# A change to a kernel

A Trainium2 kernel in raw Bass. Each change is traced through the code before it is run; then its result is given, and at the end why.

## The inputs

From the reference program:

~~~python
D_MODEL = 1024
BATCH = 1
SEQ = 256
DEPTH = 2
DEC_BATCH = 1
DEC_SEQ = 1024
PAST_LEN = 256
GRID_W = 64
N_EVEN = (DEPTH + 1) // 2
N_ODD = DEPTH // 2
A_WIDTH = D_MODEL // 2
A_GROUPS = 4
A_GROUP_DIM = A_WIDTH // A_GROUPS
CHUNK = 128
B_HEADS = 4
B_DK = (D_MODEL // 2) // B_HEADS
B_DV = (D_MODEL // 2) // B_HEADS
RET_CHUNK = 128
ROPE_BASE = 10000.0
ROPE_PAIRS_AXIS = B_DK // 4
POOL_WINDOWS = (2, 4, 8, 16)
POOL_GROUPS = len(POOL_WINDOWS)
POOL_DIM = D_MODEL // POOL_GROUPS
D_FF = 4 * D_MODEL
EPS = 1e-6
QK_W = B_HEADS * B_DK
V_W = B_HEADS * B_DV
IN_SPLITS = (A_WIDTH, 2 * A_WIDTH, 2 * A_WIDTH + QK_W, 2 * A_WIDTH + 2 * QK_W,
             2 * A_WIDTH + 2 * QK_W + V_W, 2 * A_WIDTH + 2 * QK_W + 2 * V_W)
IN_WIDTH = 2 * A_WIDTH + 2 * QK_W + 3 * V_W
OUT_WIDTH = A_WIDTH + V_W
kernel_name = "hybrid_gmlp_retention_pool_diffusion_step"
_drawn_inputs = setup_inputs
def setup_inputs(seed: int = 0) -> dict:
    key = jax.random.key(seed)
    ks = jax.random.split(key, 24)
    f32 = jnp.float32
    nrm = lambda k, shape, s: jax.random.normal(k, shape, f32) * s
    gammas = 1.0 - 2.0 ** (-5.0 - jnp.arange(B_HEADS, dtype=f32))
    decay_base = jnp.log(-jnp.log(gammas))
    return {
        "x_prompt": nrm(ks[0], (BATCH, SEQ, D_MODEL), 1.0),
        "x_sample": nrm(ks[1], (DEC_BATCH, DEC_SEQ, D_MODEL), 1.0),
        "state_ret": nrm(ks[2], (DEC_BATCH, N_EVEN, 2, B_HEADS, B_DK, B_DV), 0.5),
        "c": nrm(ks[3], (DEC_BATCH, D_MODEL), 1.0),
        "c_ctx": nrm(ks[4], (D_MODEL,), 1.0),
        "ada_w": nrm(ks[5], (DEPTH, D_MODEL, 6 * D_MODEL), 0.5 * D_MODEL ** -0.5),
        "ada_b": nrm(ks[6], (DEPTH, 6 * D_MODEL), 0.01),
        "norm_mix": 1.0 + nrm(ks[7], (DEPTH, D_MODEL), 0.05),
        "norm_mlp": 1.0 + nrm(ks[8], (DEPTH, D_MODEL), 0.05),
        "mlp_w1": nrm(ks[9], (DEPTH, D_MODEL, D_FF), D_MODEL ** -0.5),
        "mlp_w2": nrm(ks[10], (DEPTH, D_FF, D_MODEL), D_FF ** -0.5),
        "ev_w_in": nrm(ks[11], (N_EVEN, D_MODEL, IN_WIDTH), D_MODEL ** -0.5),
        "ev_w_s": nrm(ks[12], (N_EVEN, A_GROUPS, CHUNK, CHUNK), CHUNK ** -0.5),
        "ev_b_s": 1.0 + nrm(ks[13], (N_EVEN, A_GROUPS, CHUNK), 0.1),
        "ev_vnorm": 1.0 + nrm(ks[14], (N_EVEN, A_GROUPS, A_GROUP_DIM), 0.05),
        "ev_decay": decay_base[None, None, :] + nrm(ks[15], (N_EVEN, 2, B_HEADS), 0.1),
        "ev_w_out": nrm(ks[16], (N_EVEN, OUT_WIDTH, D_MODEL), OUT_WIDTH ** -0.5),
        "od_w_pool": nrm(ks[17], (N_ODD, POOL_GROUPS, POOL_DIM, POOL_DIM), POOL_DIM ** -0.5),
        "od_pool_scale": 1.0 + nrm(ks[18], (N_ODD, D_MODEL), 0.1),
        "final_norm": 1.0 + nrm(ks[19], (D_MODEL,), 0.05),
    }
def setup_inputs(seed=0):
    import zlib
    import numpy as np
    out = dict(_drawn_inputs(seed))
    spreads = {}
    factors = {'ev_b_s': 3.946,
     'ev_vnorm': 7.988,
     'state_ret': 2.749,
     'norm_mlp': 2.959,
     'od_pool_scale': 3.259}
    for name, (base, spread) in spreads.items():
        noise = np.random.default_rng([zlib.crc32(name.encode()), seed]).standard_normal(out[name].shape)
        drawn = base * np.exp(spread * noise) if base else spread * noise
        out[name] = __import__('jax').numpy.asarray(drawn.astype(out[name].dtype))
    for name, factor in factors.items():
        out[name] = (out[name] * factor).astype(out[name].dtype)
    return out
~~~

## The kernel

This version passes the check below. Parts that the changes do not touch are left out, as marked.

~~~python
import numpy as np
import concourse.bass as bass
from concourse import mybir
F32 = mybir.dt.float32
F32R = mybir.dt.float32r
ALU = mybir.AluOpType
ACT = mybir.ActivationFunctionType
P = 128
D = 1024
DT = D // P
SAMPLE, PROMPT = 1024, 256
T = SAMPLE + PROMPT
NT = T // P
NS = SAMPLE // P
HEADS = 4
HW = HEADS * P
F = 4096
UC = 256
NCH = F // UC
HT = UC // P
NMOD = 6 * DT
EPS = 1e-6
WINDOWS = (2, 4, 8, 16)
PADW = 8
PW = SAMPLE + PROMPT + 4 * PADW
TB = [(0, 512, 1), (512, 512, 1), (1024, 256, 0)]
NTB = len(TB)
GRP = NTB * DT
GRID_W = 64
IN_UNITS = ([("v", i, 512 + i * UC, True) for i in range(2)] + [("q", 0, 1024, False)]
# ... lines 31 to 34 left out
N_IN = len(IN_UNITS)
U_OUT = N_IN
N_OUT = D // UC
U_MLP = [U_OUT + N_OUT, U_OUT + N_OUT + 2 * NCH + 1]
U_POOL = U_MLP[1] - 1
IN_GROUPS = [NT if tok else NTB * HT for _, _, _, tok in IN_UNITS]
IN_CUM = [sum(IN_GROUPS[:i]) for i in range(N_IN + 1)]
ADA_BATCH = NMOD // NCH
ADA_IN_UNITS = {0: 0, 3: 1, 4: 2, 5: 3, 6: 4, 7: 5, 8: 6, 9: 7}
ADA_IN = ADA_BATCH * len(ADA_IN_UNITS)
ADA_L0 = NMOD - 2 * DT
ADA_OUT_TILES = [range(n, min(n + ADA_BATCH, ADA_L0)) for n in range(ADA_IN, ADA_L0, ADA_BATCH)]
BATCHES_IN = len(ADA_IN_UNITS)
BATCHES_L0 = BATCHES_IN + len(ADA_OUT_TILES)
BY_BLOCK = [(t, d) for t in range(NTB) for d in range(DT)]
BY_PAIR = [(t, HT * u + f) for u in range(DT // HT) for t in range(NTB) for f in range(HT)]
NORM_ORDER = [BY_BLOCK, BY_PAIR, BY_BLOCK, BY_PAIR, BY_BLOCK]
def add_numbers(order):
    out, n = {}, 0
    for t, d in order:
        if d == 0:
            out[(t, d)] = None
        else:
            out[(t, d)] = n
            n += 1
    return out
ADDS = [add_numbers(o) for o in NORM_ORDER]
ADDS_PER_NORM = GRP - NTB
RSTEPS = [(s, NS - 1 - s) for s in range(NS)] + [(NS, NS + 1), (NS + 1, NS)]
ADVANCE = [s for s in range(NT) if s != NS - 1]
R_UNITS = {11: range(0, 4), 12: range(4, 7), 13: range(7, 10)}
def advances_before(s):
    return sum(1 for a in ADVANCE if a < s)
def after(eng, sem, n):
    if isinstance(n, int) and n <= 0:
        return
    eng.wait_ge(sem, n)
def build(nc, ctx, x_prompt, x_sample, state_ret, c, c_ctx, ada_w, ada_b, norm_mix, norm_mlp, mlp_w1, mlp_w2,
          ev_w_in, ev_w_s, ev_b_s, ev_vnorm, ev_decay, ev_w_out, od_w_pool, od_pool_scale, final_norm,
          small_const, pos_const, rope_const, y_prompt, y_sample, new_state):
    KB = 1024
    base = (nc.sbuf_base + 31) // 32 * 32
    def at(name, kb, shape, dt=F32):
        return nc.alloc_sbuf_tensor_at(name, shape, dt, offset=base + int(kb * KB))
# ... lines 79 to 81 left out
    X = at("X", A_X, [P, DT, T])
# ... lines 83 to 119 left out
    def small(name, shape):
        n = int(np.prod(shape[1:])) * 4
        t = at(name, off[0], shape)
        off[0] += ((n + 31) // 32 * 32) / KB
        return t
# ... lines 125 to 146 left out
    A_V = off[0]
# ... lines 148 to 155 left out
    S = [[at("SF0", A_AD, [P, HEADS, P]), at("SF1", A_AD + 2, [P, HEADS, P])],
         [at("SB0", A_M + 18, [P, HEADS, P]), at("SB1", A_V + 8, [P, HEADS, P])]]
    assert base + (A_V + 13) * KB <= nc.sbuf_usable_end, (base + (A_V + 13) * KB, nc.sbuf_usable_end)
    bank = [nc.alloc_psum_tensor(f"bank{i}", [P, 512], F32) for i in range(8)]
    ADA_BANK, WS_BANK = bank[7], bank[6]
    ADA_COL0 = 4 * DT
    x_dram = nc.dram_tensor("x_spill", [P, DT, T], F32, kind="Internal").ap()
    a_dram = nc.dram_tensor("a_spill", [2, P, HEADS, T], F32, kind="Internal").ap()
    s_dram = nc.dram_tensor("state_spill", [2, NT, P, HEADS * P], F32, kind="Internal").ap()
    g_dram = nc.dram_tensor("gate_spill", [4, P, NT, UC], F32, kind="Internal").ap()
# ... lines 166 to 175 left out
    def sem(name, n=None):
        return nc.alloc_semaphore(name) if n is None else [nc.alloc_semaphore(f"{name}{i}") for i in range(n)]
# ... lines 178 to 206 left out
    def cols(tb):
        t0, w, _ = TB[tb]
        return slice(t0, t0 + w)
    def pair_pass(out, w_hi_ap, w_lo_ap, m_hi_ap, m_lo_ap, first, last, weights_moving=False):
        if weights_moving:
            terms = ((m_hi_ap, w_hi_ap), (m_hi_ap, w_lo_ap), (m_lo_ap, w_hi_ap))
        else:
            terms = ((w_hi_ap, m_hi_ap), (w_hi_ap, m_lo_ap), (w_lo_ap, m_hi_ap))
        for n, (a, b) in enumerate(terms):
            mm = nc.tensor.matmul(out, a, b, start=first and n == 0, stop=last and n == 2)
        return mm
    X_READY = [(xt_ev, 0), (out_ev, 0), (m2_ev[0], GRP * (NCH - 1)), (pool_ev, 0), (m2_ev[1], GRP * (NCH - 1))]
    TURN = {0: 0, 1: 1, 3: 2}
    def total_bank(q, tb):
        return (bank[6], bank[5], bank[4])[tb] if q in TURN else (bank[6], bank[0], bank[1])[tb]
    def shift(q, d, cond):
        return mod[:, q // 2, 3 * DT * (q % 2) + d, cond:cond + 1]
    def pool_dst(d):
        return 1 + (d // 2) % 2
    def xn_done(tb, d):
        return ((xn_ok, xn_v)[d % 2], 4 * tb + d // 2 + 1)
    def xn_total(q):
        return 0 if q == 0 else GRP // 2 + GRP * (TURN[q] - 1)
    def slot_free(U):
        if U < 2:
            return (ada0_mm, 8)
        if U <= U_OUT + 1:
            return (in_mm, IN_CUM[U - 1])
        if U <= U_MLP[0] + 1:
            return (out_mm, NTB * HT * (U - 2 - U_OUT + 1))
        if U == U_POOL:
            return (m1_mm[0], NTB * HT * NCH)
        if U == U_POOL + 1:
            return (m2_mm[0], GRP * NCH)
        return (pool_mm, GRP)
    block = ctx.enter_context(nc.Block())
    @block.sync
    def _(sp):
        def raw(U, view, split=DT):
            after(sp, w_lo, U)
            sp.dma_start(stage[:, :].rearrange("p (k n) -> p k n", k=split), view).then_inc(w_raw, 16)
        def raw_static(U):
            if U < U_OUT:
                raw(U, win_v[:, :, IN_UNITS[U][2]:IN_UNITS[U][2] + UC])
            elif U < U_MLP[0]:
                raw(U, wout_v[:, :, (U - U_OUT) * UC:(U - U_OUT + 1) * UC])
            elif U == U_POOL:
                raw(U, wpool_v)
            else:
                l = 1 if U > U_POOL else 0
                raw_mlp(l, (U - U_MLP[l]) // 2, (U - U_MLP[l]) % 2)
        def raw_mlp(l, ch, second):
            U = U_MLP[l] + 2 * ch + second
            if second:
                raw(U, w2_v[l][:, bass.ds(ch * HT, HT), :], HT)
            else:
                raw(U, w1_v[l][:, :, bass.ds(ch * UC, UC)])
        def ada_tile(n, l, col):
            after(sp, a_sum, n)
            sp.dma_start(ada_st[:, :, :], ada_v[l][:, :, bass.ds(col, P)]).then_inc(a_raw, 16)
        for tb in range(NTB):
            n0, n1 = TB[tb][0] // P, (TB[tb][0] + TB[tb][1]) // P
            sp.dma_start(xtok[:, n0:n1, :], x_in[tb]).then_inc(x_loaded[tb], 16)
        for i in range(8):
            sp.dma_start(ada0[i][:, :, :], ada_v[0][:, :, i * UC:(i + 1) * UC]).then_inc(ada0_in[i], 16)
        raw_static(0)
        raw_static(1)
        sp.wait_ge(xt_ev, GRP)
        sp.dma_start(x_dram, X[:, :, :]).then_inc(x_spilled, 16)
        def ada_l0(n):
            ada_tile(n, 0, (2 * DT + n) * P)
        for v in range(N_IN):
            is_u = IN_UNITS[v][0] == "u"
            n_ada = ADA_BATCH * ADA_IN_UNITS.get(v, 0)
            if v in ADA_IN_UNITS:
                ada_l0(n_ada)
            if v + 2 <= U_OUT:
                raw_static(v + 2)
            if v == 0:
                sp.wait_ge(h_lo, GRP)
                sp.dma_start(ws_raw[:, :, :], ev_w_s[0].rearrange("g i j -> i g j")).then_inc(ws_in, 16)
                sp.dma_start(bias_b[:, :, :].rearrange("p g i -> p (g i)"),
                             ev_b_s.rearrange("o g i -> o (g i)").to_broadcast([P, 4 * P])).then_inc(ws_in, 16)
            if v in ADA_IN_UNITS and not is_u:
                ada_l0(n_ada + 1)
                ada_l0(n_ada + 2)
            if is_u:
                for tb in range(NTB):
                    if tb > 0:
                        ada_l0(n_ada + tb)
                    for f in range(HT):
                        i = (IN_UNITS[v][1] * NTB + tb) * HT + f
                        g, w = HT * IN_UNITS[v][1] + f, TB[tb][1]
                        sp.wait_ge(a_hi, i + 1)
                        sp.dma_start(a_dram[0][:, g, cols(tb)], gaH[i % 2][:, 0:w].bitcast(F32)).then_inc(a_spilled[i % 2], 16)
                        sp.wait_ge(a_lo, i + 1)
                        sp.dma_start(a_dram[1][:, g, cols(tb)], gaL[i % 2][:, 0:w].bitcast(F32)).then_inc(a_spilled[i % 2], 16)
                if IN_UNITS[v][1] == 1:
                    sp.wait_ge(sp_mm, 2 * NTB * HT)
                    sp.dma_start(rope[:, :, :], rope_const).then_inc(rope_in, 16)
            if v == 8:
                sp.wait_ge(rot_ok, 2 * HEADS)
                sp.dma_start(tab[:, :, :, :].rearrange("p a h i -> p (a h i)"), pos_const).then_inc(pos_in, 16)
            if v == 10:
                sp.wait_ge(a_sum, ADA_IN)
                for d in range(2):
                    sp.dma_start(S[d][0][:, :, :], state_ret[0, 0, d].rearrange("h d e -> d h e")).then_inc(state_in, 16)
            for st in R_UNITS.get(v, ()):
                for d in range(2):
                    n, b = RSTEPS[st][d], st % 2
                    if st == 0:
                        sp.wait_ge(state_in, 32)
                    elif st == NS:
                        sp.wait_ge(zero_ok, d + 1)
                    else:
                        sp.wait_ge(s_ok, 2 * advances_before(st - 1) + d + 1)
                    sp.dma_start(s_dram[d][n], S[d][b][:, :, :].rearrange("p h e -> p (h e)")).then_inc(s_out[b], 16)
        sp.wait_ge(in_mm, IN_CUM[N_IN])
        sp.wait_ge(a_spilled[0], 16 * 2 * NTB * HT)
        sp.wait_ge(a_spilled[1], 16 * 2 * NTB * HT)
        sp.wait_ge(s_ok, 2 * len(ADVANCE))
        for d in range(2):
            sp.dma_start(new_state[0, 0, d].rearrange("h d e -> d h e"), S[d][NT % 2][:, :, :]).then_inc(new_out, 16)
        sp.wait_ge(s_out[0], 16 * NT)
        sp.wait_ge(s_out[1], 16 * NT)
        sp.wait_ge(new_out, 32)
        sp.wait_ge(gate_out, 16 * 4)
        def chunk_loads(k):
            after(sp, gm_f, k - 1)
            after(sp, gm_b, k - 1)
            for d in range(2):
                sp.dma_start(gt[k % 2][:, d, :, :],
                             g_dram[2 * d:2 * d + 2, :, k, :].rearrange("h p n -> p h n")).then_inc(gate_in[k % 2], 16)
            after(sp, y_mm, 2 * (k - 1))
            for d in range(2):
                sp.dma_start(S[d][k % 2][:, :, :].rearrange("p h e -> p (h e)"), s_dram[d][k]).then_inc(s_back[k % 2], 16)
        chunk_loads(0)
        chunk_loads(1)
        sp.dma_start(hH[:, 0:HEADS, :].bitcast(F32), a_dram[0]).then_inc(a_back, 16)
        sp.dma_start(hL[:, 0:HEADS, :].bitcast(F32), a_dram[1]).then_inc(a_back, 16)
        raw_static(U_OUT + 1)
        sp.wait_ge(x_spilled, 16)
        for k in range(2, NT):
            chunk_loads(k)
            for tb in range(2):
                if k == 4 * (tb + 1) + 2:
                    sp.wait_ge(sc_mm, 4 * (tb + 1))
                    sp.wait_ge(qd_ok, 8 * (tb + 1))
                    sp.dma_start(X[:, :, cols(tb)], x_dram[:, :, cols(tb)]).then_inc(x_back, 16)
        if 4 * 2 + 2 >= NT:
            sp.wait_ge(qd_ok, 16)
            sp.dma_start(X[:, :, cols(1)], x_dram[:, :, cols(1)]).then_inc(x_back, 16)
        sp.wait_ge(sc_mm, NT)
        sp.wait_ge(qd_ok, 2 * NT)
        sp.dma_start(X[:, :, cols(2)], x_dram[:, :, cols(2)]).then_inc(x_back, 16)
        sp.wait_ge(y_mm, 2 * NT)
        for u in range(N_OUT):
            tiles = ADA_OUT_TILES[u] if u < len(ADA_OUT_TILES) else []
            for n in tiles[:1]:
                ada_l0(n)
            raw_static(U_OUT + 2 + u)
            for n in tiles[1:]:
                ada_l0(n)
        def mlp0_loads(ch, next0, next1):
            n0 = ADA_L0 + ADA_BATCH * ch
            col = ADA_BATCH * P * ch
            ada_tile(n0, 1, col)
            next0()
            ada_tile(n0 + 1, 1, col + P)
            next1()
            ada_tile(n0 + 2, 1, col + 2 * P)
        with sp.Fori(0, NCH - 1) as ch:
            mlp0_loads(ch, lambda: raw_mlp(0, ch + 1, 0), lambda: raw_mlp(0, ch + 1, 1))
        mlp0_loads(NCH - 1, lambda: raw_static(U_POOL), lambda: raw_static(U_MLP[1]))
        raw_static(U_MLP[1] + 1)
        with sp.Fori(1, NCH) as ch:
            raw_mlp(1, ch, 0)
            raw_mlp(1, ch, 1)
        for n in range(NT):
            sp.wait_ge(yt_eva, n + 1)
            sp.wait_ge(yt_evv, n + 1)
            sp.dma_start(y_out[n], ytok[:, n, :]).then_inc(y_done, 16)
        sp.wait_ge(new_out, 32)
        sp.wait_ge(y_done, 16 * NT)
    @block.scalar
    def _(act):
        def split_hi(U, free, slot):
            act.wait_ge(w_raw, 16 * (U + 1))
            act.wait_ge(*free)
            nc.scalar.activation(ringH[slot][:, :], stage[:, :], ACT.Copy).then_inc(w_hi, 1)
        def split_static(U):
            split_hi(U, slot_free(U), U % 2)
        def square(q, i):
            t, d = NORM_ORDER[q][i]
            add, w = ADDS[q][(t, d)], TB[t][1]
            ready, base_n = X_READY[q]
            act.wait_ge(ready, base_n + i + 1)
            if add is None:
                dst = acc2[q % 2][:, cols(t)]
            else:
                after(act, sum_add, ADDS_PER_NORM * q + add - 1)
                dst = sq_b[add % 2][:, 0:w]
            nc.scalar.activation(dst, X[:, d, cols(t)], ACT.Square).then_inc(sq_ok, 1)
        def rms(q, tb):
            act.wait_ge(sum_mm, NTB * q + tb + 1)
            nc.scalar.activation(acc2[q % 2][:, cols(tb)], total_bank(q, tb)[:, 0:TB[tb][1]], ACT.Sqrt, bias=eps_t[:, :],
                                 scale=1.0 / D).then_inc(rms_ok, 1)
        def apply_hi(q, tb):
            w, cond = TB[tb][1:]
            act.wait_ge(gain_ok, (1, 2, 0, 5)[q])
            for d in range(DT):
                i = GRP * TURN[q] + DT * tb + d
                if q == 0:
                    act.wait_ge(hs_ok, i + 1)
                    nc.scalar.activation(hH[:, d, cols(tb)], hs_b[i % 2][:, 0:w], ACT.Copy).then_inc(h_hi, 1)
                else:
                    act.wait_ge(xn_ok, xn_total(q) + DT * tb + d + 1)
                    nc.scalar.activation(hH[:, d, cols(tb)], xn_b[i % 2][:, 0:w], ACT.Identity,
                                         scale=gain[q][:, d, cond:cond + 1], bias=shift(q, d, cond)).then_inc(h_hi, 1)
        act.dma_start(csm[:, :], small_const).then_inc(const_in, 16)
        vecs = [(0, c_ctx.rearrange("(k p) -> k p", p=P)), (8, c[0].rearrange("(k p) -> k p", p=P)),
                (16, norm_mix.rearrange("l (k p) -> (l k) p", p=P)), (32, norm_mlp.rearrange("l (k p) -> (l k) p", p=P)),
                (48, final_norm.rearrange("(k p) -> k p", p=P)), (56, od_pool_scale[0].rearrange("(k p) -> k p", p=P)),
                (64, ev_vnorm[0])]
        for r, v in vecs:
            act.dma_start(rows[r:r + v.shape[0], :], v).then_inc(const_in, 16)
        act.dma_start(ada_rows[0:2 * NMOD, :], ada_b.rearrange("l (k p) -> (l k) p", p=P)).then_inc(const_in, 16)
        act.dma_start(dec[:, :], ev_decay.rearrange("o a h -> o (a h)").to_broadcast([P, 8])).then_inc(const_in, 16)
        act.wait_ge(const_in, 16 * 10)
        nc.scalar.activation(dec[:, :], dec[:, :], ACT.Exp).then_inc(dec_exp, 1)
        act.wait_ge(dec_neg, 1)
        nc.scalar.activation(kd[:, 0:4], ned[:, 0:4], ACT.Exp, scale=csm[:, P:P + 1]).then_inc(dec_tab, 1)
        nc.scalar.activation(kd[:, 4:8], ned[:, 4:8], ACT.Exp, scale=csm[:, P + 1:P + 2]).then_inc(dec_tab, 1)
        nc.scalar.activation(cd[:, :], ned[:, :], ACT.Exp, scale=float(P)).then_inc(dec_tab, 1)
        act.wait_ge(vec_ev, 1)
        nc.scalar.activation(sc2[:, :, :].rearrange("p k c -> p c k"), vec[:, 0:16].rearrange("p (c k) -> p c k", c=2),
                             ACT.Silu).then_inc(silu_ok, 1)
        act.wait_ge(fill_ok, 2)
        for i in range(GRP):
            square(0, i)
            if i == 2 * DT - 1:
                rms(0, 0)
        rms(0, 1)
        rms(0, 2)
        for b in range(4):
            act.wait_ge(ada0_mm, 2 * (b + 1))
            nc.scalar.activation(mod_rows[0:2, 512 * b:512 * (b + 1)], bank[b][0:2, :], ACT.Copy).then_inc(row_ok, 1)
            if b == 1:
                act.wait_ge(w_raw, 16)
                nc.scalar.activation(ringH[0][:, :], stage[:, :], ACT.Copy).then_inc(w_hi, 1)
        def swap_halves(hd):
            after(act, rot_ok, hd - 1)
            act.wait_ge(in_ev, IN_CUM[IN_UNITS.index(("qk"[hd // HEADS], hd % HEADS // HT, 1024 + P * (hd - hd % HT), False))] + HT + hd % HT + 1)
            for a, b in ((0, P // 2), (P // 2, 0)):
                act.dma_start(swap[hd % 2][a:a + P // 2, :], qk[b:b + P // 2, hd, 0:SAMPLE]).then_inc(swap_in[hd % 2], 16)
        G, gates = 0, 0
        for ui, (kind, half, _, tok) in enumerate(IN_UNITS):
            for g in range(IN_GROUPS[ui]):
                if ui == 0 and g in (0, 4, 8):
                    apply_hi(0, g // 4)
                if ui == 10 and g == 1:
                    act.wait_ge(pos_in, 16)
                    for a in range(4):
                        for h in range(HEADS):
                            e = nc.scalar.activation(tab[:, a, h, :], tab[:, a, h, :], ACT.Exp,
                                                     scale=ned[:, 4 * (a % 2) + h:4 * (a % 2) + h + 1])
                    e.then_inc(tab_exp, 1)
                act.wait_ge(in_mm, G + 1)
                if tok:
                    src = bank[G if ui == 0 and g < 8 else G % 4][:, 0:UC]
                    lo, hi = half * UC, (half + 1) * UC
                    if kind == "v":
                        ev = nc.scalar.activation(vtok[:, g, lo:hi], src, ACT.Gelu_apprx_tanh)
                    elif kind == "val":
                        if half == 0 and g == 0:
                            for s in a_spilled:
                                act.wait_ge(s, 16 * 2 * NTB * HT)
                        ev = nc.scalar.activation(val[:, g, lo:hi], src, ACT.Copy)
                    else:
                        if g == 0:
                            act.wait_ge(rot_ok, 2 * HEADS)
                            after(act, gate_out, 16 * gates)
                        ev = nc.scalar.activation(gate_st[:, g, :], src, ACT.Silu)
                else:
                    tb, f = g // HT, g % HT
                    w = TB[tb][1]
                    src = bank[G % 4][:, 0:w]
                    if kind == "u":
                        i = (half * NTB + tb) * HT + f
                        if i == 0:
                            act.wait_ge(ws_ev, 1)
# ... lines 498 to 552 left out
        def mlp(l, ch, first=False, last=False):
            q = 2 * l + 1
            U = U_MLP[l] + 2 * ch
            n0 = NTB * HT * ch
            def hidden_hi(g):
                act.wait_ge(sqr_ok[l], n0 + g + 1)
                if g == 0:
                    after(act, m2_mm[l], GRP * ch)
                act_ = nc.scalar.activation(midH[:, g % HT, cols(g // HT)], r_b[g % 3][:, 0:TB[g // HT][1]], ACT.Copy)
                act_.then_inc(mid_hi[l], 1)
            if first:
                apply_hi(q, 0)
                apply_hi(q, 1)
            for g in range(NTB * HT):
                if first and g == 2:
                    apply_hi(q, 2)
                act.wait_ge(m1_mm[l], n0 + g + 1)
                after(act, mid_lo[l], n0 + g - 2)
                nc.scalar.activation(r_b[g % 3][:, 0:TB[g // HT][1]], bank[g % 2][:, 0:TB[g // HT][1]],
                                     ACT.Relu).then_inc(relu_ok[l], 1)
                if g == 0:
                    split_hi(U + 1, slot_free(U_MLP[l] + 1) if first else (m2_mm[l], GRP * ch), (U_MLP[l] + 1) % 2)
                if g > 0:
                    hidden_hi(g - 1)
# ... lines 577 to 579 left out
            if last:
# ... lines 581 to 585 left out
                rms(2 * l + 2, 2)
        mlp(0, 0, first=True)
        with act.Fori(1, NCH - 1) as ch:
            mlp(0, ch)
# ... lines 590 to 592 left out
        def pool_hs(d):
            act.wait_ge(pxn, d + 1)
            for p0, t0, w, cond in segs:
                a = prow[d % 2][0][:, p0:p0 + w]
                e = nc.scalar.activation(a, a, ACT.Identity, scale=gain[2][:, d, cond:cond + 1], bias=shift(2, d, cond))
            e.then_inc(ph, 1)
        def pool_hi(d):
            act.wait_ge(pp, d + 1)
            for p0, t0, w, cond in segs:
                e = nc.scalar.activation(hH[:, d, t0:t0 + w], prow[d % 2][pool_dst(d)][:, p0:p0 + w], ACT.Copy)
            e.then_inc(p_hi, 1)
# ... lines 604 to 617 left out
        rms(3, 2)
        mlp(1, 0, first=True)
        with act.Fori(1, NCH - 1) as ch:
            mlp(1, ch)
# ... lines 622 to 626 left out
    def _(pool):
        def split_lo(U, slot=None):
            slot = U % 2 if slot is None else slot
            pool.wait_ge(w_hi, U + 1)
            nc.gpsimd.tensor_tensor(ringL[slot][:, :], stage[:, :], ringH[slot][:, :].bitcast(F32),
                                    ALU.subtract).then_inc(w_lo, 1)
        def add_square(q, i):
            t, d = NORM_ORDER[q][i]
            add = ADDS[q][(t, d)]
            if add is None:
                return
            pool.wait_ge(sq_ok, GRP * q + i + 1)
            after(pool, sum_add, ADDS_PER_NORM * q + add)
            nc.gpsimd.tensor_tensor(acc2[q % 2][:, cols(t)], acc2[q % 2][:, cols(t)], sq_b[add % 2][:, 0:TB[t][1]], ALU.add).then_inc(sum_add, 1)
        def apply_xn(q, tb):
            pool.wait_ge(rstd_ok, NTB * q + tb + 1)
            for d in range(DT):
                i = GRP * TURN[q] + DT * tb + d
                after(pool, h_lo, i - 1)
                nc.gpsimd.tensor_tensor(xn_b[i % 2][:, 0:TB[tb][1]], X[:, d, cols(tb)], acc2[q % 2][:, cols(tb)],
                                        ALU.mult).then_inc(xn_ok, 1)
        def ada_product(n, pr):
            pool.wait_ge(a_raw, 16 * (n + 1))
            pool.wait_ge(silu_ok, 1)
            c0, c1 = (sc2[:, :, i].unsqueeze(2).to_broadcast([P, DT, P]) for i in range(2))
            nc.gpsimd.tensor_tensor(ada_pr[pr][:, :, :], ada_st[:, :, :], c0, ALU.mult).then_inc(a_pr, 1)
            nc.gpsimd.tensor_tensor(ada_st[:, :, :], ada_st[:, :, :], c1, ALU.mult).then_inc(a_pr, 1)
# ... lines 654 to 663 left out
        def rotate_cos(hd):
            pool.wait_ge(rope_in, 16)
            pool.wait_ge(swap_in[hd % 2], 32 * (hd // 2 + 1))
            nc.gpsimd.tensor_tensor(qk[:, hd, 0:SAMPLE], qk[:, hd, 0:SAMPLE], rope[:, 0, :], ALU.mult).then_inc(rot_c, 1)
# ... lines 668 to 717 left out
        for u in range(N_OUT):
# ... lines 719 to 723 left out
            if u < N_OUT - 1:
                split_lo(U_OUT + 2 + u)
        def mlp(l, ch, first=False, last=False):
            if first:
                for tb in range(NTB):
                    apply_xn(2 * l + 1, tb)
            if first:
                pool.wait_ge(h_lo, GRP * (l + 2))
            split_lo(U_MLP[l] + 2 * ch + 1, (U_MLP[l] + 1) % 2)
# ... lines 733 to 739 left out
            if last:
                for i in range(GRP):
                    add_square(2 * l + 2, i)
        mlp(0, 0, first=True)
        with pool.Fori(1, NCH - 1) as ch:
            mlp(0, ch)
# ... lines 746 to 754 left out
        def pool_xn(d):
            after(pool, p_lo, d - 1)
            for p0, t0, w in segs:
                e = nc.gpsimd.tensor_tensor(prow[d % 2][0][:, p0:p0 + w], X[:, d, t0:t0 + w], acc2[0][:, t0:t0 + w], ALU.mult)
            e.then_inc(pxn, 1)
        def pool_lo(d):
            pool.wait_ge(p_hi, d + 1)
            for p0, t0, w in segs:
                e = nc.gpsimd.tensor_tensor(hL[:, d, t0:t0 + w], prow[d % 2][pool_dst(d)][:, p0:p0 + w],
                                            hH[:, d, t0:t0 + w].bitcast(F32), ALU.subtract)
            e.then_inc(p_lo, 1)
# ... lines 766 to 774 left out
        for i in range(6 * (DT // 2 - 1), GRP):
            add_square(3, i)
        mlp(1, 0, first=True)
        with pool.Fori(1, NCH - 1) as ch:
            mlp(1, ch)
        mlp(1, NCH - 1, last=True)
    @block.vector
    def _(dve):
        V = nc.vector
        def rstd(q, tb):
            dve.wait_ge(rms_ok, NTB * q + tb + 1)
            V.reciprocal(acc2[q % 2][:, cols(tb)], acc2[q % 2][:, cols(tb)]).then_inc(rstd_ok, 1)
        def gains(q, dst=None):
            l, m = q // 2, q % 2
            v0 = (32 if m else 16) + DT * l
            V.scalar_tensor_tensor(out=gain[q][:, :, :], in0=mod[:, l, 3 * DT * m + DT:3 * DT * m + 2 * DT, :], scalar=1.0,
                                   in1=vec[:, v0:v0 + DT].unsqueeze(2).to_broadcast([P, DT, 2]),
                                   op0=ALU.add, op1=ALU.mult).then_inc(gain_ok, 1)
        def mods(l, j0, j1, col, nth, copies=2):
            V.tensor_tensor(mod[:, l, j0:j1, :],
                            ADA_BANK[:, col:col + 2 * copies * (j1 - j0)].rearrange("p (j c r) -> p j c r", c=2, r=copies)[:, :, :, 0],
                            adab[:, NMOD * l + j0:NMOD * l + j1].unsqueeze(2).to_broadcast([P, j1 - j0, 2]),
                            ALU.add).then_inc(mod_ok, 1)
            dve.wait_ge(mod_ok, nth)
# ... lines 799 to 818 left out
        def ada_reduce(n, j, pr, batch):
            if pr == 1 and j == 0:
                after(dve, a_mm, batch)
            elif j == 0:
                after(dve, a_slo, batch)
            for i, src in enumerate((ada_pr[pr], ada_st)):
                dve.wait_ge(a_pr, 2 * n + i + 1)
                e = V.tensor_reduce(ada_sum[pr][:, j, i, :], src[:, :, :].rearrange("p k n -> p n k"), mybir.AxisListType.X,
                                    ALU.add)
            e.then_inc(a_sum, 1)
        def ada_halves(n, pr, batch, tiles=ADA_BATCH):
            dve.wait_ge(a_sum, n + 1)
            after(dve, a_mm, batch)
            V.tensor_copy(ada_sH[pr][:, 0:tiles, :, :], ada_sum[pr][:, 0:tiles, :, :]).then_inc(a_shi, 1)
            dve.wait_ge(a_shi, batch + 1)
            V.tensor_tensor(ada_sL[pr][:, 0:tiles, :, :], ada_sum[pr][:, 0:tiles, :, :], ada_sH[pr][:, 0:tiles, :, :].bitcast(F32),
                            ALU.subtract).then_inc(a_slo, 1)
        def update(mm, n, ev, src, gate_ap, t, d, own):
            dve.wait_ge(mm, n)
            if own is not None:
                after(dve, *own)
            V.scalar_tensor_tensor(out=X[:, d, cols(t)], in0=src[:, 0:TB[t][1]], scalar=gate_ap, in1=X[:, d, cols(t)],
                                   op0=ALU.mult, op1=ALU.add).then_inc(ev, 1)
# ... lines 842 to 864 left out
        def ada_batch(b):
            for j in range(ADA_BATCH):
                ada_reduce(ADA_BATCH * b + j, j, 0, b)
            ada_halves(ADA_BATCH * b + ADA_BATCH - 1, 0, b)
# ... lines 869 to 893 left out
                i, tb = NTB * HT * half + g6, g6 // HT
                g, w = HT * half + g6 % HT, TB[tb][1]
                dve.wait_ge(sp_mm, i + 1)
                after(dve, a_lo, i - 1)
                chunks = dict(c=w // P)
                V.scalar_tensor_tensor(out=ga[i % 2][:, 0:w].rearrange("p (c i) -> p c i", **chunks),
                                       in0=bank[4 + i % 2][:, 0:w].rearrange("p (c i) -> p c i", **chunks),
                                       scalar=vec[:, 64 + g:65 + g],
                                       in1=bias_b[:, g, :].unsqueeze(1).to_broadcast([P, w // P, P]),
                                       op0=ALU.mult, op1=ALU.add).then_inc(t_ok, 1)
                dve.wait_ge(t_ok, i + 1)
                dve.wait_ge(in_ev, IN_CUM[ui] + g6 + 1)
                V.tensor_tensor(ga[i % 2][:, 0:w], ga[i % 2][:, 0:w], ug[i % 2][:, 0:w], ALU.mult).then_inc(a_ok, 1)
                if g6 % 2 == 1:
                    ada_reduce(ADA_BATCH * b + g6 // 2, g6 // 2, 0, b)
            ada_halves(ADA_BATCH * b + ADA_BATCH - 1, 0, b)
        dve.wait_ge(rope_in, 16)
        for hd in range(2 * HEADS):
            dve.wait_ge(swap_in[hd % 2], 32 * (hd // 2 + 1))
            V.tensor_tensor(swap[hd % 2][:, :], swap[hd % 2][:, :], rope[:, 1, :], ALU.mult).then_inc(rot_s, 1)
            dve.wait_ge(rot_s, hd + 1)
            dve.wait_ge(rot_c, hd + 1)
            V.tensor_tensor(qk[:, hd, 0:SAMPLE], qk[:, hd, 0:SAMPLE], swap[hd % 2][:, :], ALU.add).then_inc(rot_ok, 1)
            if hd % 2 == 1:
                ada_batch(3 + hd // 2)
        ada_batch(BATCHES_IN - 1)
        dve.wait_ge(a_mm, BATCHES_IN)
        mods(0, 2 * DT, 5 * DT, ADA_COL0, 2)
        gains(1)
        dve.wait_ge(dec_tab, 3)
        dve.wait_ge(state_in, 32)
        for j, st in enumerate(ADVANCE):
            for d in range(2):
                dve.wait_ge(kt_mm, 2 * j + d + 1)
                after(dve, kv_mm, 2 * (j - 2) + d + 1)
                V.tensor_tensor(kx[j % 2][:, d, :, :], bank[4 + d][:, :].rearrange("p (h e) -> p h e", h=HEADS),
                                kd[:, 4 * d:4 * d + 4].unsqueeze(2).to_broadcast([P, HEADS, P]), ALU.mult).then_inc(kx_ok, 1)
            for d in range(2):
                src, dst = S[d][st % 2], S[d][(st + 1) % 2]
                dve.wait_ge(kv_mm, 2 * j + d + 1)
                after(dve, s_ok, 2 * (j - 1) + d + 1)
                if st == NS:
                    dve.wait_ge(zero_ok, 2)
                after(dve, s_out[(st + 1) % 2], 16 * 2 * ((st + 1) // 2))
                for h in range(HEADS):
                    e = V.scalar_tensor_tensor(out=dst[:, h, :], in0=src[:, h, :], scalar=cd[:, 4 * d + h:4 * d + h + 1],
                                               in1=bank[6 + d][:, h * P:(h + 1) * P], op0=ALU.mult, op1=ALU.add)
                e.then_inc(s_ok, 1)
        dve.wait_ge(tab_ok, 2)
        dve.wait_ge(gate_out, 16 * 4)
        for k in range(NT + 3):
            if k < NT:
                dve.wait_ge(sc_mm, k + 1)
                after(dve, y_mm, 2 * (k - 1))
                for d in range(2):
                    V.tensor_tensor(pt[k % 2][:, d, :, :], bank[k % 2][:, :].rearrange("p (h i) -> p h i", h=HEADS),
                                    tab[:, d, :, :], ALU.mult).then_inc(pt_ok, 1)
            m = k - 3
            if 0 <= m < NT:
                dve.wait_ge(b_hi, m + 1)
                V.tensor_tensor(hL[:, HEADS:DT, m * P:(m + 1) * P], bank[6 + m % 2][:, :].rearrange("p (h i) -> p h i", h=HEADS),
                                hH[:, HEADS:DT, m * P:(m + 1) * P].bitcast(F32), ALU.subtract).then_inc(b_lo, 1)
            m = k - 2
            if 0 <= m < NT:
                dve.wait_ge(yn_ok, 2 * m + 1)
                dve.wait_ge(gate_in[m % 2], 32 * (m // 2 + 1))
                y0 = yn[m % 2][:, 0, :, :].rearrange("p h e -> p (h e)")
                V.tensor_tensor(y0, y0, gt[m % 2][:, 0, :, :].rearrange("p a n -> p (a n)"), ALU.mult).then_inc(gm_f, 1)
            n = k - 1
            if 0 <= n < NT:
                for d in range(2):
                    dve.wait_ge(y_mm, 2 * n + d + 1)
                    for h in range(HEADS):
                        e = V.bn_stats(rst[n % 2][:, HEADS * d + h, :], bank[2 + 2 * (n % 2) + d][:, h * P:(h + 1) * P])
                e.then_inc(y_bn, 1)
                dve.wait_ge(y_bn, n + 1)
                after(dve, yn_ok, 2 * (n - 1))
                for j in range(2 * HEADS):
                    e = V.bn_aggr(rmv[n % 2][:, j, :], rst[n % 2][:, j, :])
                e.then_inc(y_stat, 1)
                dve.wait_ge(y_sd, n + 1)
                V.reciprocal(rmv[n % 2][:, :, 1], rmv[n % 2][:, :, 1]).then_inc(y_rstd, 1)
                dve.wait_ge(y_rstd, n + 1)
                V.scalar_tensor_tensor(out=rnm[n % 2][:, :], in0=rmv[n % 2][:, :, 0], scalar=-1.0, in1=rmv[n % 2][:, :, 1],
                                       op0=ALU.mult, op1=ALU.mult).then_inc(y_nmr, 1)
        dve.wait_ge(x_back, 16 * NTB)
        dve.wait_ge(mod_ok, 2)
        for i, (t, d) in enumerate(BY_PAIR):
            update(out_mm, i + 1, out_ev, bank[i % 4], mod[:, 0, 2 * DT + d, TB[t][2]:TB[t][2] + 1], t, d, None)
            if i == GRP - NTB:
                rstd(1, 0)
            u, j = i // (NTB * HT), i % (NTB * HT) // 2
            if i % 2 == 1 and u < len(ADA_OUT_TILES) and j < len(ADA_OUT_TILES[u]):
                ada_reduce(ADA_OUT_TILES[u][j], j, 1, BATCHES_IN + u)
                if j == len(ADA_OUT_TILES[u]) - 1:
                    ada_halves(ADA_OUT_TILES[u][j], 1, BATCHES_IN + u, j + 1)
        dve.wait_ge(a_mm, BATCHES_L0)
        mods(0, 5 * DT, NMOD, ADA_COL0 + 4 * 3 * DT, 3)
        rstd(1, 1)
        rstd(1, 2)
        def mlp(l, ch, first=False, last=False):
            n0 = NTB * HT * ch
            n_ada = ADA_L0 + ADA_BATCH * ch
            def hidden_lo(g):
                dve.wait_ge(mid_hi[l], n0 + g + 1)
                w = TB[g // HT][1]
                V.tensor_tensor(midL[:, g % HT, cols(g // HT)], r_b[g % 3][:, 0:w],
                                midH[:, g % HT, cols(g // HT)].bitcast(F32), ALU.subtract).then_inc(mid_lo[l], 1)
            if first:
                dve.wait_ge(gain_ok, 2 if l == 0 else 5)
                apply(2 * l + 1, 0)
                apply(2 * l + 1, 1)
            for g in range(NTB * HT):
                if first and g == 2:
                    apply(2 * l + 1, 2)
                dve.wait_ge(relu_ok[l], n0 + g + 1)
                r = r_b[g % 3][:, 0:TB[g // HT][1]]
                V.tensor_tensor(r, r, r, ALU.mult).then_inc(sqr_ok[l], 1)
                if g > 0:
                    hidden_lo(g - 1)
                if l == 0 and g == 3:
                    ada_reduce(n_ada, 0, 1, BATCHES_L0 + ch)
            hidden_lo(NTB * HT - 1)
            for i, (t, d) in enumerate(BY_BLOCK):
                if l == 0 and i in (2, DT + 2):
                    j = 1 if i == 2 else 2
                    ada_reduce(n_ada + j, j, 1, BATCHES_L0 + ch)
                if l == 0 and i == DT + 5:
                    ada_halves(n_ada + ADA_BATCH - 1, 1, BATCHES_L0 + ch)
                n = GRP * ch + i
                update(m2_mm[l], n + 1, m2_ev[l], bank[2 + i % 4], mod[:, l, 5 * DT + d, TB[t][2]:TB[t][2] + 1], t, d,
                       (m2_ev[l], n + 1 - GRP))
                if last and i == 2 * DT - 1:
                    rstd(2 * l + 2, 0)
            if last:
                rstd(2 * l + 2, 1)
                rstd(2 * l + 2, 2)
        mlp(0, 0, first=True)
        with dve.Fori(1, NCH - 1) as ch:
            mlp(0, ch)
        mlp(0, NCH - 1, last=True)
        dve.wait_ge(a_mm, BATCHES_L0 + NCH)
        mods(1, 0, NMOD, 0, 4)
        gains(2)
        V.tensor_tensor(gpool[:, :, :], mod[:, 1, 2 * DT:3 * DT, :], vec[:, 56:56 + DT].unsqueeze(2).to_broadcast([P, DT, 2]),
                        ALU.mult).then_inc(gain_ok, 1)
        gains(3)
        dve.wait_ge(gain_ok, 5)
        def pooled(d):
            g = d // 2
            row = prow[d % 2]
            dve.wait_ge(ph, d + 1)
            steps = [(1, 0, (1, PW), 1, 0), (2, 1, (2, PW - 1), 1, 1), (1, 2, (4, PW - 3), 2, 2), (2, 1, (8, PW - 7), 4, 4)]
            for dst, src, (a, b), back, ahead in steps[:g + 1]:
                V.tensor_tensor(row[dst][:, a:b], row[src][:, a - back:b - back], row[src][:, a + ahead:b + ahead],
                                ALU.add).then_inc(pw, 1)
                pw_n[0] += 1
                dve.wait_ge(pw, pw_n[0])
            res = row[pool_dst(d)]
            for p0, w in ((PADW, SAMPLE), (SAMPLE + 3 * PADW, PROMPT)):
                for side, a in ((0, p0), (1, p0 + w - PADW)):
                    e = V.tensor_tensor(res[:, a:a + PADW], res[:, a:a + PADW], edges[:, g, side, :], ALU.mult)
            e.then_inc(pe_ok, 1)
            dve.wait_ge(pe_ok, d + 1)
            V.scalar_tensor_tensor(out=res[:, PADW:PW - PADW], in0=res[:, PADW:PW - PADW], scalar=1.0 / WINDOWS[g],
                                   in1=row[0][:, PADW:PW - PADW], op0=ALU.mult, op1=ALU.subtract).then_inc(pp, 1)
        def pool_updates(g):
            for i in range(6 * g, 6 * (g + 1)):
                if i == GRP - NTB + 1:
                    rstd(3, 0)
                t, d = BY_PAIR[i]
                update(pool_mm, i + 1, pool_ev, bank[i % 4], gpool[:, d, TB[t][2]:TB[t][2] + 1], t, d, None)
        pw_n = [0]
        dve.wait_ge(pz_ok, 1)
        for d in range(DT):
            pooled(d)
            if d >= 3 and d % 2 == 1:
                pool_updates(d // 2 - 1)
        pool_updates(DT // 2 - 1)
        rstd(3, 1)
        rstd(3, 2)
        mlp(1, 0, first=True)
        with dve.Fori(1, NCH - 1) as ch:
            mlp(1, ch)
        mlp(1, NCH - 1, last=True)
        dve.wait_ge(rstd_ok, NTB * 5)
        for t, d in BY_BLOCK:
            V.scalar_tensor_tensor(out=yT[:, d, cols(t)], in0=X[:, d, cols(t)], scalar=vec[:, 48 + d:49 + d],
                                   in1=acc2[0][:, cols(t)], op0=ALU.mult, op1=ALU.mult).then_inc(yt_ok, 1)
        for n in range(NT):
            dve.wait_ge(yt_mm, 2 * n + 2)
            V.tensor_copy(ytok[:, n, 512:1024], bank[(2 * n + 1) % 4][:, :]).then_inc(yt_evv, 1)
    @block.tensor
    def _(pe):
        def ada_total(batch, tiles, pr, col):
            pe.wait_ge(a_slo, batch + 1)
            for j in range(tiles):
                for i in range(2):
                    out = ADA_BANK[:, col(4 * j + 2 * i)]
                    nc.tensor.matmul(out, ada_sH[pr][:, j, i, :], ones_r[:, 0:2], start=True, stop=False)
                    mm = nc.tensor.matmul(out, ada_sL[pr][:, j, i, :], ones_r[:, 0:2], start=False, stop=True)
            mm.then_inc(a_mm, 1)
        def total(q, tb):
            need = 1 + max(a for (t, d), a in ADDS[q].items() if t == tb and a is not None)
            pe.wait_ge(sum_add, ADDS_PER_NORM * q + need)
            nc.tensor.matmul(total_bank(q, tb)[:, 0:TB[tb][1]], ones[:, :], acc2[q % 2][:, cols(tb)], start=True, stop=True).then_inc(sum_mm, 1)
        pe.wait_ge(const_in, 16 * 10)
        nc.tensor.transpose(bank[5][:, 0:68], rows[0:68, :], ident[0:68, 0:68]).then_inc(vec_mm, 1)
        nc.tensor.transpose(bank[4][:, 0:2 * NMOD], ada_rows[0:2 * NMOD, :], ident[0:2 * NMOD, 0:2 * NMOD]).then_inc(vec_mm, 1)
        pe.wait_ge(fill_ok, 2)
        for tb in range(NTB):
            pe.wait_ge(x_loaded[tb], 16)
            n0 = TB[tb][0] // P
            for d in range(DT):
                i = DT * tb + d
                after(pe, xt_ev, i - 3)
                for n in range(TB[tb][1] // P):
                    mm = nc.tensor.transpose(bank[i % 4][:, n * P:(n + 1) * P], xtok[:, n0 + n, d * P:(d + 1) * P], ident)
                mm.then_inc(xt_mm, 1)
        pe.wait_ge(silu_ok, 1)
        pe.wait_ge(xt_ev, GRP)
        for i in range(8):
            pe.wait_ge(ada0_in[i], 16)
            for k in range(DT):
                mm = nc.tensor.matmul(bank[i // 2][0:2, UC * (i % 2):UC * (i % 2 + 1)], sc2[:, k, :], ada0[i][:, k, :],
                                      start=(k == 0), stop=(k == DT - 1))
            mm.then_inc(ada0_mm, 1)
            if i in (0, 3, 5):
                total(0, (0, 3, 5).index(i))
        for j in range(2 * DT):
            after(pe, row_ok, j // 4 + 1)
            mm = nc.tensor.transpose(ADA_BANK[:, 2 * j:2 * j + 2], mod_rows[0:2, j * P:(j + 1) * P], ident[0:2, 0:2])
        mm.then_inc(row_mm, 1)
        def state_keys(st):
            j = ADVANCE.index(st)
            for d in range(2):
                n = RSTEPS[st][d]
                if j == 0:
                    pe.wait_ge(rot_ok, 2 * HEADS)
                after(pe, kx_ok, 2 * (j - 1) + d + 1)
                for h in range(HEADS):
                    mm = nc.tensor.transpose(bank[4 + d][:, h * P:(h + 1) * P], qk[:, HEADS + h, n * P:(n + 1) * P], ident)
                mm.then_inc(kt_mm, 1)
        def state_values(st):
            j = ADVANCE.index(st)
            for d in range(2):
                n = RSTEPS[st][d]
                pe.wait_ge(kx_ok, 2 * j + d + 1)
                after(pe, s_ok, 2 * (j - 1) + d + 1)
                if j == 0:
                    pe.wait_ge(mod_ok, 2)
                for h in range(HEADS):
                    mm = nc.tensor.matmul(bank[6 + d][:, h * P:(h + 1) * P], kx[j % 2][:, d, h, :],
                                          val[:, n, h * P:(h + 1) * P], start=True, stop=True)
                mm.then_inc(kv_mm, 1)
        G = 0
        pe.wait_ge(mod_ok, 1)
        for ui, (kind, half, _, tok) in enumerate(IN_UNITS):
            pe.wait_ge(w_lo, ui + 1)
            wH, wL = (r[ui % 2][:, :].rearrange("p (k n) -> p k n", k=DT) for r in (ringH, ringL))
            if ui == 0:
# ... lines 1155 to 1165 left out
                G = IN_GROUPS[0]
# ... lines 1167 to 1234 left out
        G = 0
        for u in range(N_OUT):
            U = U_OUT + u
# ... lines 1238 to 1256 left out
        def ada_of_chunk(ch):
            c2 = 4 * ADA_BATCH * ch
            ada_total(BATCHES_L0 + ch, ADA_BATCH, 1,
                      lambda i: slice(c2 + i, c2 + i + 2) if isinstance(ch, int) else bass.ds(c2 + i, 2))
        def mlp(l, ch, first=False, last=False):
            UA, n0 = U_MLP[l] + 2 * ch, NTB * HT * ch
            sa, sb_ = U_MLP[l] % 2, (U_MLP[l] + 1) % 2
            aH, aL = (r[sa][:, :].rearrange("p (k n) -> p k n", k=DT) for r in (ringH, ringL))
            bH, bL = (r[sb_][:, :].rearrange("p (k n) -> p k n", k=HT) for r in (ringH, ringL))
            pe.wait_ge(w_lo, UA + 1)
            if first:
                for k in range(DT):
                    pe.wait_ge(h_lo, GRP * (l + 1) + k + 1)
                    for f in range(HT):
                        mm = pair_pass(bank[f][:, 0:TB[0][1]], aH[:, k, f * P:(f + 1) * P], aL[:, k, f * P:(f + 1) * P],
                                       hH[:, k, cols(0)], hL[:, k, cols(0)], k == 0, k == DT - 1)
                        if k == DT - 1:
                            mm.then_inc(m1_mm[l], 1)
            for tb in range(1 if first else 0, NTB):
                if first:
                    pe.wait_ge(h_lo, GRP * (l + 1) + DT * (tb + 1))
                for f in range(HT):
                    g = HT * tb + f
                    after(pe, relu_ok[l], n0 + g - 1)
                    for k in range(DT):
                        mm = pair_pass(bank[g % 2][:, 0:TB[tb][1]], aH[:, k, f * P:(f + 1) * P], aL[:, k, f * P:(f + 1) * P],
                                       hH[:, k, cols(tb)], hL[:, k, cols(tb)], k == 0, k == DT - 1)
                    mm.then_inc(m1_mm[l], 1)
                if tb == 0 and l == 0 and not first:
                    ada_of_chunk(ch - 1)
            pe.wait_ge(w_lo, UA + 2)
            for tb in range(NTB):
                pe.wait_ge(mid_lo[l], n0 + HT * (tb + 1))
                for d in range(DT):
                    i = DT * tb + d
# ... lines 1292 to 1298 left out
            if last:
                total(2 * l + 2, NTB - 1)
        mlp(0, 0, first=True)
        with pe.Fori(1, NCH - 1) as ch:
            mlp(0, ch)
# ... lines 1304 to 1318 left out
        total(3, NTB - 1)
        mlp(1, 0, first=True)
        with pe.Fori(1, NCH - 1) as ch:
            mlp(1, ch)
# ... lines 1323 to 1332 left out
_INS = ["x_prompt", "x_sample", "state_ret", "c", "c_ctx", "ada_w", "ada_b", "norm_mix", "norm_mlp", "mlp_w1", "mlp_w2",
        "ev_w_in", "ev_w_s", "ev_b_s", "ev_vnorm", "ev_decay", "ev_w_out", "od_w_pool", "od_pool_scale", "final_norm"]
_OUTS = [((1, PROMPT, D), "float32"), ((1, SAMPLE, D), "float32"), ((1, 1, 2, HEADS, P, P), "float32")]
# ... lines 1336 to 1356 left out
def kernel(**inputs):
# ... lines 1358 to 1362 left out
    for name, a in [(n, inputs[n]) for n in _INS] + list(constants().items()):
        a = np.ascontiguousarray(a)
        arrays[f"in_{name}_dram"] = a
        args.append(nc.dram_tensor(f"in_{name}_dram", a.shape, mybir.dt.from_np(a.dtype), kind="ExternalInput").ap())
    for i, (shape, dtype) in enumerate(_OUTS):
        args.append(nc.dram_tensor(f"out_{i}_dram", shape, mybir.dt.from_np(np.dtype(dtype)), kind="ExternalOutput").ap())
# ... lines 1369 to 1373 left out
~~~

## The check

Each version is built for the chip and then run in the instruction-level simulator with its race detector on. The run must end, and the outputs must be finite and agree with the reference within bounds. A version can fail by a data race, a semaphore race, a deadlock, NaN or inf, wrong values, a read of memory that it has not written, or a refusal by the build. The simulator fills memory that was never written with NaN and refuses most reads of bytes that still belong to an earlier tile.

## Change 1, to the kernel above

~~~diff
--- before.py
+++ after.py
@@ -373,8 +373,8 @@
             ada_tile(n0, 1, col)
             next0()
             ada_tile(n0 + 1, 1, col + P)
+            ada_tile(n0 + 2, 1, col + 2 * P)
             next1()
-            ada_tile(n0 + 2, 1, col + 2 * P)
         with sp.Fori(0, NCH - 1) as ch:
             mlp0_loads(ch, lambda: raw_mlp(0, ch + 1, 0), lambda: raw_mlp(0, ch + 1, 1))
         mlp0_loads(NCH - 1, lambda: raw_static(U_POOL), lambda: raw_static(U_MLP[1]))
@@ -1011,14 +1011,14 @@
                 V.tensor_tensor(r, r, r, ALU.mult).then_inc(sqr_ok[l], 1)
                 if g > 0:
                     hidden_lo(g - 1)
-                if l == 0 and g == 3:
+                if l == 0 and g == (3 if first else 1):
                     ada_reduce(n_ada, 0, 1, BATCHES_L0 + ch)
             hidden_lo(NTB * HT - 1)
             for i, (t, d) in enumerate(BY_BLOCK):
-                if l == 0 and i in (2, DT + 2):
-                    j = 1 if i == 2 else 2
+                if l == 0 and i in (1, DT + 1):
+                    j = 1 + i // DT
                     ada_reduce(n_ada + j, j, 1, BATCHES_L0 + ch)
-                if l == 0 and i == DT + 5:
+                if l == 0 and i == DT + 4:
                     ada_halves(n_ada + ADA_BATCH - 1, 1, BATCHES_L0 + ch)
                 n = GRP * ch + i
                 update(m2_mm[l], n + 1, m2_ev[l], bank[2 + i % 4], mod[:, l, 5 * DT + d, TB[t][2]:TB[t][2] + 1], t, d,
~~~

### Trace

1. The diff, hunk by hunk.
   - SP, `mlp0_loads`: `ada_tile(n0 + 2, ...)` moves before `next1()`. It touches `ada_st`, `stage`, `a_raw`, `w_raw`, and waits on `a_sum` and `w_lo`.
   - DVE, `mlp`: for l=0 the reduction of tile 0 moves from g==3 to g==1, except in the first chunk. It touches `ada_sum[1][:,0]`, `a_pr`, `a_mm`, `a_sum`.
   - DVE, update loop: tiles 1 and 2 move from i=2,10 to i=1,9, with `j = 1 + i // DT`. `ada_halves` moves from i=13 to i=12.

2. Indices. DT=8. At i=1, j=1+0=1; at i=9, j=1+1=2. Tiles still run 0, 1, 2, then halves at 12 > 9. `ada_halves` waits `a_sum` n_ada+3, which the j=2 reduction supplies. The numbering of `a_sum` and `a_slo` is unchanged.

3. Does moving tile 2's load overwrite `ada_st` while it is in use? `after(sp, a_sum, n)` with n=n0+2 needs reductions up to n0+1. Each increments after the reads of both `ada_pr[1]` and `ada_st`, and those wait on both products. One `a_raw` load is in flight at a time, so `16 * (n + 1)` is met only by its own loads. No overlap arises.

4. `stage`: `next1` still has `after(sp, w_lo, U)`. For ch=0 it loads U_MLP[0]+3 after unit +2 is split. Only one `w_raw` load is outstanding, as before.

5. Can SP now block in a circle? For chunk ch, A=U_MLP[0]+2ch. SP: tile n0; `next0` (waits w_lo A+2); tile n0+1 (a_sum n0+1); tile n0+2 (a_sum n0+2); `next1` (w_lo A+3). The new predecessor of `next1` is reduction n0+1, at DVE i=1. That needs update 0, hence the second-layer matmuls of this chunk, which use unit A+1, already split. Unit A+3 is used only in chunk ch+1. Nothing before i=1 needs `next1`. The last call, ch=15, loads U_MLP[1], needed only by layer 1.

6. DVE at g==1, middle chunk ch=7: `after(dve, a_mm, batch)` wants BATCHES_L0+7. PE raises it in `ada_of_chunk(6)`, placed after tb==0, i.e. after g=0 and g=1. DVE at g==1 has passed `relu_ok` n0+2, so PE finished g=1. PE's next wait, `a_slo` BATCHES_L0+7, comes from chunk 6's halves, already in DVE's past. It is satisfied before PE needs relu for g=2. Chunk 15 (last, not first) has the same shape with `ada_of_chunk(14)`.

7. Same point, `a_pr`: Pool must have made product n0. Pool's `split_lo(A+1)` waits for ACT's `split_hi` at g==0, which needs `m2_mm` GRP*ch (all of the previous chunk) and `w_raw` for A+1. That load is the previous `next1`, behind reduction n0-2, done at the previous i=1. Tile n0 waits `a_sum` n0, also done. None of this needs DVE beyond g=1.

8. The exact position of products in Pool's `mlp` is left out, as are ACT's lines after `hidden_hi(g - 1)`. Could split A+2 precede product n0? Its ring slot is read through all six first-layer groups, so a safe `split_hi(A+2)` follows m1 group 5, hence after ACT's g=5 wait and `hidden_hi(4)` needing five squares. With the former DVE stall at g==3, only four squares would exist, a deadlock in the passing version. So product n0 comes first there, and g==1 is no worse.

9. First chunk: Pool waits `h_lo` GRP*(l+2) before continuing, and DVE's `apply(2*l+1, 2)` comes at g==2. A reduction at g==1 would close a circle. `3 if first else 1` keeps it behind the apply, so this closes.

10. At i=1 rather than 2: does product n0+1 need update 1? Its load needs a_sum n0+1 and w_lo A+2. If split A+2 precedes it, that needs `next0`, m1 completion and ACT's hidden work, all independent of update 1. Product n0+2 at i=9 now has its load issued earlier, with no `next1` ahead. PE merely stalls on `m2_ev` for banks 2..5.

11. `ada_sum[1]` reuse: j=0 waits `a_mm`, which follows `a_slo` of the old batch, so the old halves have read it. `ada_sH[1]` and `ada_sL[1]` are rewritten at i=12 under the same `a_mm` wait. No operand shapes, engines or banks change.

12. The riskiest access is the g==1 reduction; `if tb == 0 and l == 0 and not first: ada_of_chunk(ch - 1)` supplies its `a_mm`, and the first-chunk exception removes the circle. Remaining doubt lies in Pool's unseen order. The forecast is a pass.

Verdict before the run: it passes the check (chance of passing: 90 in 100).

### Result

The version passed the check.

## Why change 1 passed

A near version deadlocked:

~~~text
DeadlockException: Deadlock detected!
simulate(): machine quiescent with 21 timeline(s) still parked — deadlock:
  core 0 I-10147: parked on SemWait { wait: SyncWait { sync_type: semaphore, id: 144, ant_name: Some("h_lo"), wait_mode: sem_ge_imm, wait_value: Some(48), wait_reg: None }, receive_overhead_ns: 12 }
  core 0 I-12545: parked on SemWait { wait: SyncWait { sync_type: semaphore, id: 133, ant_name: Some("w_lo"), wait_mode: sem_ge_reg, wait_value: None, wait_reg: Some("SP_tmp_481") }, receive_overhead_ns: 0 }
[cut]
~~~

From that version to this one:

~~~diff
--- before.py
+++ after.py
@@ -1012,5 +1012,5 @@
                 if g > 0:
                     hidden_lo(g - 1)
-                if l == 0 and g == 1:
+                if l == 0 and g == (3 if first else 1):
                     ada_reduce(n_ada, 0, 1, BATCHES_L0 + ch)
             hidden_lo(NTB * HT - 1)
~~~

The place that could break is the first layer-0 chunk. In `mlp(0, 0, first=True)` Pool runs `pool.wait_ge(h_lo, GRP * (l + 2))`, which is 24*2 = 48, before `split_lo` and the later lines where the ada products must be. DVE subtracts the low halves in `apply`: blocks 0 and 1 before the g loop bring `h_lo` to 24 + 16 = 40. Block 2, at `if first and g == 2`, brings it to 48. `ada_reduce` waits `a_pr` for both products of tile 0. At g==1 in this chunk DVE would wait for Pool while Pool waits for the eight low halves DVE makes at g==2.

The near version's line `if l == 0 and g == 1:` does this. Its message shows a wait for `h_lo` at 48. By the code that instruction is PE's block-2 wait: with `h_lo` at 40 Pool stops earlier, in `apply_xn` for block 2, before its own wait for the same value. SP is parked on `w_lo` with a register value, likely `next0`, which needs the split Pool makes after its wait. The guard `(3 if first else 1)` puts the first reduction after block 2.

In later chunks no `apply` remains. `a_mm` comes from `ada_of_chunk(ch - 1)` after groups 0 and 1, which DVE at g==1 has already seen through `relu_ok`. The rule comes from the code: DVE must not wait for a value of Pool's before giving what Pool waits for before it supplies that value.

On a chip. No chip run of this version is shown, and a pass in the simulator leaves that open.

The trace in hindsight. The forecast was right. Step 9 decided it: it names the wait for `h_lo` and the apply at g==2, and says a reduction at g==1 "would close a circle", which the near version's run bears out. Step 6 closes the middle chunks by the order of `ada_of_chunk(ch - 1)`. Step 8 places the products in Pool's `mlp` by inference, since those lines are left out, and step 10 assumes how PE waits for `m2_ev`, also left out. The pass settles step 12's doubt over Pool's unseen order for this simulated kernel.

To carry over. When a cross-engine wait moves earlier in a loop body, check the peeled first trip by itself: list what the other engine waits for before it supplies the awaited value, and whether this engine still has to produce it after the new place.
